# A change to a kernel

A Trainium2 kernel in raw Bass. Each change is traced through the code before it is run; then its result is given, and at the end why.

## The inputs

From the reference program:

~~~python
D_MODEL = 1024
BATCH = 1
SEQ = 256
DEPTH = 2
HEAD_DIM = 64
RET_DIM = D_MODEL // 4
RET_HEADS = RET_DIM // HEAD_DIM
RET_CHUNK = 128
SSD_DIM = D_MODEL // 2
SSD_HEADS = SSD_DIM // HEAD_DIM
SSD_GROUPS = 2
SSD_STATE = 64
SSD_CONV = 4
SSD_CHUNK = 128
SSD_CONV_DIM = SSD_DIM + 2 * SSD_GROUPS * SSD_STATE
SWA_DIM = D_MODEL // 4
SWA_HEADS = SWA_DIM // HEAD_DIM
SWA_KV_HEADS = 2
SWA_KV_DIM = SWA_KV_HEADS * HEAD_DIM
WINDOW = 128
REL_BUCKETS = 32
REL_MAX_DIST = WINDOW
MIX_DIM = RET_DIM + SSD_DIM + SWA_DIM
IN_SIZES = (RET_DIM, RET_DIM, RET_DIM, RET_DIM,
            SSD_DIM, SSD_CONV_DIM, SSD_HEADS,
            SWA_DIM, SWA_KV_DIM, SWA_KV_DIM)
IN_DIM = sum(IN_SIZES)
D_FF = 2816
N_EXPERTS = 8
TOP_K = 2
D_FF_EXPERT = 3584
N_DENSE = (DEPTH + 1) // 2
N_MOE = DEPTH // 2
DEEPNORM_ALPHA = (2 * DEPTH) ** 0.25
DEEPNORM_BETA = (8 * DEPTH) ** -0.25
LN_EPS = 1e-5
CHUNK = 64
N_MEM = 256
MLSTM_HEADS = 4
MLSTM_WIDTH = D_MODEL
QKV_BLOCK = 4
MLSTM_CONV = 4
def setup_inputs(seed=0):
    out = dict(first_inputs(seed))
    for name, value in second_inputs(seed + 1).items():
        if name != "x":
            out[name + "_2"] = value
    return out
def setup_inputs(seed=0):
    import zlib
    import numpy as np
    out = dict(_drawn_inputs(seed))
    spreads = {}
    factors = {'conv_b': 3.517,
     'ssd_norm_w': 2.783,
     'sinks': 7.304,
     'router_b': 4.965,
     'ml_conv_b_2': 3.308,
     'ml_norm_g_2': 6.043,
     'ml_skip_2': 8.0,
     'cv_ln_g_2': 4.883,
     'cv_ln_b_2': 5.718,
     'cv_b_pw_2': 3.518,
     'norm_x_2': 8.0,
     'norm_mem_2': 8.0,
     'norm_ffn_2': 2.706,
     'ffn_b_up_2': 2.691,
     'ffn_dw_b_2': 2.776,
     'final_norm_2': 2.786}
    for name, (base, spread) in spreads.items():
        noise = np.random.default_rng([zlib.crc32(name.encode()), seed]).standard_normal(out[name].shape)
        drawn = base * np.exp(spread * noise) if base else spread * noise
        out[name] = __import__('jax').numpy.asarray(drawn.astype(out[name].dtype))
    for name, factor in factors.items():
        out[name] = (out[name] * factor).astype(out[name].dtype)
    return out
~~~

## The kernel

This version passes the check below. Parts that the changes do not touch are left out, as marked.

~~~python
import math
import numpy as np
import concourse.bass as bass
from concourse import mybir
from contextlib import ExitStack
F32 = mybir.dt.float32
F32R = mybir.dt.float32r
I32 = mybir.dt.int32
ACT = mybir.ActivationFunctionType
ALU = mybir.AluOpType
AX = mybir.AxisListType.X
AP = bass.AP
D = 1024
S = 256
# ... lines 15 to 25 left out
C_ID, C_INV, C_ONE, C_TRI, C_NEG, C_SW = 0, 128, 160, 288, 416, 672
# ... lines 27 to 149 left out
    def up(self, *step):
        self.n += self.unit
        self.total = max(self.total, self.n)
        if step:
            assert self.at.setdefault(step, self.n) == self.n, step
        return self.sem, self.unit
    def __call__(self, *step):
        return self.sem, self.at[step] if counted[0] else 1
    def last(self):
        return self.sem, self.n
# ... lines 160 to 172 left out
def emit_program(nc, ctx, A, out):
# ... lines 174 to 179 left out
    RAW = sb("RAW", [128, NRAW, USZ])
# ... lines 181 to 184 left out
    X = sb("X", [128, 2, D])
    CST = sb("CST", [128, C_HOT])
    PC = sb("PC", [128, 12 * 128])
    AR = sb("AR", [128, ARENA])
    MOD = sb("MOD", [128, 2, 48])
# ... lines 190 to 194 left out
    PS = ctx.enter_context(nc.psum_tensor("PS", [128, 8, 512], F32))
    ident = CST[:, C_ID:C_ID + 128]
    ones = CST[:, C_ONE:C_ONE + 128]
# ... lines 198 to 243 left out
    pe_front, act_front, dve_front = sig("pe_front"), sig("act_front"), sig("dve_front")
    pe_ada, dve_ada = sig("pe_ada"), sig("dve_ada")
# ... lines 246 to 282 left out
    def pcols(name, n, i=0):
        o = pc_at[name] + i
        return PC[:, o:o + n]
    def modc(l, part, c):
        return MOD[:, l, 8 * part + c:8 * part + c + 1]
# ... lines 288 to 297 left out
    ring, slot_of, before, held = [0, 1], [], [], {}
# ... lines 299 to 326 left out
    def load(s, i):
        if before[i] is not None:
            s.wait_ge(*(used if before[i] in whole else lo)(last_use.get(before[i], before[i])))
        elif slot_of[i] in (2, 3):
            s.wait_ge(*dve_ada("step", ADA1 - 1))
            s.wait_ge(*pe_ada("sum", 2))
        elif slot_of[i] == NRAW + 4:
            s.wait_ge(*dve_ada("step", 7))
# ... lines 335 to 375 left out
    def mm_down(t, i, LH, LL, banks, first, last, finished=None):
# ... lines 377 to 449 left out
    def turn(t, parts):
        for d, s_ in parts:
            n = s_.shape[0]
            z = t.transpose(d, s_, ident[0:n, 0:n])
        return z
    XF = ar(0, 8, 256)
    def pe_to_fm(t, tag, src, banks, half=None, order=(0, 1, 2, 3), ready=None):
        for n, cp in enumerate(order):
# ... lines 458 to 464 left out
            turn(t, [(PS[:, b, 256 * ci + 128 * tt:256 * ci + 128 * tt + 128],
                      src[:, tt, 128 * (2 * cp + ci):128 * (2 * cp + ci) + 128])
                     for ci in range(2) for tt in range(2)]).then_inc(*pe_fm.up(tag, cp))
    def keep_clock(t, bank, n):
        for _ in range(n):
            t.matmul(PS[:, bank, 0:256], ident, CST[:, C_ONE:C_ONE + 256], start=True, stop=True)
    def pe_rows_to_fm(t, tag, src, half, free=None, spare=5):
        for tt in range(2):
            if tt:
                keep_clock(t, spare, 3)
            for cp in range(4):
# ... lines 476 to 481 left out
                z = turn(t, [(PS[:, cp, 256 * ci + 128 * tt:256 * ci + 128 * tt + 128],
# ... lines 483 to 505 left out
    def act_fm_biased(a, tag, banks, func, scale, bias, cols=XF):
        for cp in range(4):
            a.wait_ge(*pe_fm(tag, cp))
            for ci in range(2):
                c = 2 * cp + ci
                z = a.activation(cols[:, c, :], fm_bank(banks, cp, ci), func, bias=bias(c), scale=scale(c))
# ... lines 512 to 540 left out
        a.wait_ge(*sv(*step, "plus1"))
        a.activation(w, u, ACT.Ln).then_inc(*sa.up(*step, "ln"))
    def dve_softplus(v, sa, sv, dst, src, sign, tmps, *step, between=(None, None)):
        x, tt, u, w, z = tmps
        v.tensor_scalar(x, src, sign, None, ALU.mult).then_inc(*sv.up(*step, "signed"))
        if between[0]:
            between[0]()
        v.wait_ge(*sa(*step, "exp"))
        v.tensor_scalar(u, tt, 1.0, None, ALU.add).then_inc(*sv.up(*step, "plus1"))
        v.wait_ge(*sv(*step, "plus1"))
        if between[1]:
            between[1]()
        v.wait_ge(*sa(*step, "ln"))
        v.tensor_scalar(u, u, -1.0, None, ALU.add).then_inc(*sv.up())
        v.wait_ge(*sv.last())
        v.tensor_scalar(z, u, 0.0, None, ALU.is_equal).then_inc(*sv.up())
        v.wait_ge(*sv.last())
        v.tensor_tensor(u, u, z, ALU.add).then_inc(*sv.up())
        v.wait_ge(*sv.last())
        v.reciprocal(u, u).then_inc(*sv.up())
        v.tensor_tensor(w, w, tt, ALU.mult).then_inc(*sv.up())
        v.wait_ge(*sv.last())
        v.tensor_tensor(w, w, u, ALU.mult).then_inc(*sv.up())
        v.tensor_tensor(z, z, tt, ALU.mult).then_inc(*sv.up())
        v.wait_ge(*sv.last())
        v.tensor_tensor(w, w, z, ALU.add).then_inc(*sv.up())
        v.wait_ge(*sv.last())
        v.scalar_tensor_tensor(dst, x, 0.0, w, ALU.max, ALU.add).then_inc(*sv.up(*step))
    ADA, ADA_OF, ADA_SUM = [], {}, ((0, 0, 16), (0, 16, 16), (0, 32, 8), (1, 0, 16), (1, 16, 16), (1, 32, 16), (0, 40, 8))
    STAGE = ([ar(8192 + 2048 * i, 2048) for i in range(4)], [RAW[:, 2, 0:1024], RAW[:, 2, 1024:2048]],
             [ar(8192, 2048), ar(10240, 2048)])
    SUMMED = (ar(2304, 2048), RAW[:, 3, :], RAW[:, 3, 0:1024], ar(12288, 2048), ar(14336, 2048), ar(12288, 2048),
              ar(5120, 1024))
    SAME_SUM = {2: 1, 5: 3}
    def ada_plan():
        last, stage_m = {}, [[], [], []]
        def step(n, stage, parts):
            m, slots = len(ADA), STAGE[stage]
            k = len(stage_m[stage])
            ADA.append((n, parts, (0, 4, 0)[stage] + k % len(slots), slots[k % len(slots)],
                        stage_m[stage][k - len(slots)] if k >= len(slots) else None, last.get((n, parts[0][1]))))
            stage_m[stage].append(m)
            last[n, parts[0][1]] = ADA_OF[n] = m
        for k in range(8):
            step(0, 0, ((k, 0, 2048),))
        for k in range(8):
            for c0 in (0, 1024):
                step(1, 1, ((k, c0, 1024),))
        for k in range(8):
            step(2, 1, ((k, 0, 1024),))
        for n in (3, 4, 5):
            for k in range(8):
                step(n, 2, ((k, 0, 2048),))
            for k in ((0,), (2,), (4, 6))[n - 3]:
                step(6, 2, ((k, 0, 1024), (k + 1, 0, 1024)))
    ada_plan()
    ADA1 = 32
    def ada_load(s, m):
        n, parts, sl, slot, prev, _ = ADA[m]
        l, q, _ = ADA_SUM[n]
        k, c0, cols = parts[0]
        if prev is not None:
            s.wait_ge(*dve_ada("step", prev))
        elif m == ADA1:
            s.wait_ge(*dve_res("z", 0, 0, 1))
        o, r = 128 * q + c0, 128 * len(parts)
        s.dma_start(slot.rearrange("p (c n) -> p c n", n=cols) if len(parts) > 1 else slot,
                    A["w_ada"][l][128 * k:128 * k + r, o:o + cols].rearrange("(c p) n -> p c n", p=128) if len(parts) > 1
                    else A["w_ada"][l][128 * k:128 * k + r, o:o + cols]).then_inc(*ada_in[sl].up(m))
    def ada_step(v, m):
        n, parts, sl, slot, _, before_ = ADA[m]
        v.wait_ge(*ada_in[sl](m))
        for i, (k, c0, cols) in enumerate(parts):
            o, src = SUMMED[n][:, c0:c0 + cols], slot[:, cols * i:cols * i + cols]
            if k == 0:
                if n in SAME_SUM:
                    v.wait_ge(*pe_ada("sum", SAME_SUM[n]))
                v.wait_ge(*dve_front("c"))
                z = v.tensor_scalar(o, src, pcol("c", 0), None, ALU.mult)
            else:
# ... lines 621 to 626 stand in the diff
            z = t.matmul(PS[:, bank, at + j:at + j + 128], SUMMED[n][:, 128 * j:128 * j + 128], ones, start=True, stop=True)
        z.then_inc(*pe_ada.up("sum", n))
    def dve_ada_sum(v, n, bank, at=0):
        l, q0, r = ADA_SUM[n]
        v.wait_ge(*pe_ada("sum", n))
        z = v.tensor_tensor(MOD[:, l, q0:q0 + r], PS[:, bank, at:at + r], pcols(f"b_ada{l}", r, q0), ALU.add)
        for q in (8, 16, 32, 40):
            if q0 <= q < q0 + r:
                z.then_inc(*dve_ada.up())
                v.wait_ge(*dve_ada.last())
                z = v.tensor_scalar(MOD[:, l, q:q + 8], MOD[:, l, q:q + 8], 1.0, None, ALU.add)
        z.then_inc(*dve_ada.up("mod", n))
    def sp_front(s):
        s.dma_start(CST[:, 0:C_ONE], A["cst"][:, 0:C_ONE]).then_inc(*cst0.up())
        for m in range(8):
            ada_load(s, m)
            if m == 3:
                s.dma_start(ones, A["cst"][:, C_ONE:C_ONE + 128]).then_inc(*one_in.up())
    def sp_rows(s):
        for k in range(2):
            s.dma_start(X[:, k, :], A["x"][0, 128 * k:128 * k + 128, :]).then_inc(*xin.up())
    def sp_tables(s):
        s.dma_start(CST[:, C_TRI:C_HOT], A["cst"][:, C_TRI:C_HOT]).then_inc(*cst.up())
    def pe_front_program(t):
        t.wait_ge(*cst0.all())
        t.wait_ge(*c_in.all())
        turn(t, [(PS[:, 3, 0:8], PR[0:8, 0, :])]).then_inc(*pe_front.up("c"))
        t.wait_ge(*par0.all())
        turn(t, [(PS[:, 0, 0:128], PR[:, 0, :])]).then_inc(*pe_front.up("param", 0))
        t.wait_ge(*dve_front("posrow"))
        t.matmul(PS[:, 2, 0:80], ONER, SROW, start=True, stop=True)
        for k in range(2):
            z = t.matmul(PS[:, 2, 128 + k:129 + k], POSF[:, 128 * k:128 * k + 128], ONER[:, 0:1], start=True, stop=True)
        z.then_inc(*pe_front.up("small"))
        t.wait_ge(*par.all())
        turn(t, [(PS[:, 1, 0:late_at - 128], PR[0:late_at - 128, 1, :])]).then_inc(*pe_front.up("param", 1))
        t.wait_ge(*hot.all())
        for h in range(4):
            if h == 3:
                t.wait_ge(*act_front("bias", 0))
            t.matmul(PS[:, 4 + h % 3, 0:384], view(relb[0:33, h:h + 1], [0, 128]), HOT[0:33, :], start=True,
# ... lines 668 to 677 stand in the diff
    RB = ar(4352, 4, 384)
    scr = nc.dram_tensor("scr_bias", [4, 128, 384], F32)
    def act_front_program(a):
        for n, (tile, dst, src) in enumerate(row_dmas):
            if tile == 0:
                a.dma_start(dst, src).then_inc(*(par0 if n else c_in).up())
        a.dma_start(POSI, A["positions"]).then_inc(*small.up())
        o = 0
        for src, n in ((A["dt_bias"], 16), (A["a_log"], 16), (A["d_skip"], 16), (A["sinks"], 8), (A["router_b"], 8),
                       (A["ml_b_gate_2"], 16)):
            a.dma_start(SROW[:, o:o + n], AP(src.tensor, src.offset, [[n, 1], [1, n]])).then_inc(*small.up())
            o += n
        for tile, dst, src in row_dmas:
            if tile:
                a.dma_start(dst, src).then_inc(*par.up())
        a.wait_ge(*dve_front("ones"))
        a.dma_start(relb[0:32, :], A["rel_bias"]).then_inc(*hot.up())
        a.dma_start(HOT[0:33, :], A["cst"][0:33, C_HOT:C_N]).then_inc(*hot.up())
        a.wait_ge(*pe_front("param", 0))
        a.activation(PC[:, 8:128], PS[:, 0, 8:128], ACT.Copy).then_inc(*act_front.up("param", 0))
        a.wait_ge(*pe_front("small"))
        a.activation(posf, PS[:, 2, 128:130], ACT.Copy)
        a.activation(view(dtb, [1, 80]), PS[:, 2, 0:80], ACT.Copy).then_inc(*act_front.up("small"))
        a.wait_ge(*act_front.last())
        a.activation(alog, alog, ACT.Exp).then_inc(*act_front.up("alog"))
        a.wait_ge(*pe_front("param", 1))
        a.activation(PC[:, 128:late_at], PS[:, 1, 0:late_at - 128], ACT.Copy).then_inc(*act_front.up("param", 1))
        for h in range(4):
            a.wait_ge(*pe_front("bias", h))
            a.activation(RB[:, h, :], PS[:, 4 + h % 3, 0:384], ACT.Copy).then_inc(*act_front.up("bias", h))
        split_hi(a)
        split_hi(a)
    def act_rotary(a):
        a.wait_ge(*pool_mix("angle"))
        a.activation(SIN, ang, ACT.Sin).then_inc(*act_front.up("sin"))
        a.activation(COS, ang, ACT.Sin, scale=0.5).then_inc(*act_front.up("cos"))
    def act_bias_out(a):
        a.wait_ge(*act_front("bias", 3))
        a.dma_start(scr[:].rearrange("h p n -> p h n"), RB).then_inc(*bias_out.up())
    def act_bias_in(a):
        a.wait_ge(*bias_out.all())
        scr0 = scr[0, 0:1, 0:1]
        for h in range(4):
            a.dma_start(BT[:, h, :], AP(scr0.tensor, h * 128 * 384 + 127, [[383, 128], [1, 256]])).then_inc(*bias_in.up())
    def pool_rotary(g):
        g.wait_ge(*act_front("small"))
        g.wait_ge(*cst0.all())
        for k in range(2):
            z = g.tensor_scalar(ang[:, k, :], CST[:, C_INV:C_INV + 32], posf[:, k:k + 1], None, ALU.mult)
        z.then_inc(*pool_mix.up())
        g.wait_ge(*pool_mix.last())
        magic = 12582912.0
        g.tensor_scalar(kk, ang, 1.0 / (2 * math.pi), magic, ALU.mult, ALU.add).then_inc(*pool_mix.up())
        g.wait_ge(*pool_mix.last())
        g.tensor_scalar(kk, kk, magic, None, ALU.subtract).then_inc(*pool_mix.up())
        c1 = 6.28125
        c2 = float((np.array([2 * math.pi - c1], np.float32).view(np.uint32) & np.uint32(0xFFFFF000)).view(np.float32)[0])
        for cc in (c1, c2, 2 * math.pi - c1 - c2):
            g.wait_ge(*pool_mix.last())
            g.tensor_scalar(turns, kk, cc, None, ALU.mult).then_inc(*pool_mix.up())
            g.wait_ge(*pool_mix.last())
            g.tensor_tensor(ang, ang, turns, ALU.subtract).then_inc(*pool_mix.up())
        g.wait_ge(*pool_mix.last())
        g.tensor_scalar(ang, ang, math.pi, -math.pi, ALU.min, ALU.max).then_inc(*pool_mix.up("angle"))
    def dve_front_program(v):
        v.memset(ONER, 1.0)
        v.memset(relb[0:64, :], 1.0).then_inc(*dve_front.up("ones"))
        v.wait_ge(*pe_front("c"))
        v.tensor_copy(PC[:, 0:8], PS[:, 3, 0:8]).then_inc(*dve_front.up("c"))
        for m in range(8):
            ada_step(v, m)
            if m == 2:
                v.wait_ge(*small.all())
# ... lines 751 to 757 stand in the diff
        v.tensor_tensor(COS, COS, COS, ALU.mult).then_inc(*dve_front.up())
        v.wait_ge(*dve_front.last())
        v.tensor_scalar(COS, COS, -2.0, 1.0, ALU.mult, ALU.add).then_inc(*dve_front.up("rotary"))
    def act_late_params(a, n):
        if n == 0:
            a.wait_ge(*dve_fm(("f", 0), "lo", 3))
            a.dma_start(WR[:, :, :], A["router_w"][0].rearrange("(c p) n -> p c n", p=128)).then_inc(*misc.up())
        for dst, src in late_dmas[n::7]:
            a.dma_start(dst, src).then_inc(*par_late.up())
    def pe_late_params(t, g):
        if g == 0:
            t.wait_ge(*par_late.all())
        if g == 2:
            t.wait_ge(*act_front("late", 0))
        turn(t, [(PS[:, 2 + g % 2, 128 * (i - 4 * g):128 * (i - 4 * g) + r], PR2(i)[0:r, :])
                 for i in range(4 * g, min(4 * g + 4, 10)) for r in (min(128, late_n - 128 * i),)]).then_inc(
            *pe_front.up("late", g))
    def act_late_columns(a, parts):
        for g in parts:
            o, n = late_at + 512 * g, min(512, late_n - 512 * g)
            a.wait_ge(*pe_front("late", g))
            a.activation(PC[:, o:o + n], PS[:, 2 + g % 2, 0:n], ACT.Copy).then_inc(*act_front.up("late", g))
    def pe_rows(t, tag, cols, bank=0):
        for h in range(2):
            turn(t, [(PS[:, bank + h, 128 * c:128 * c + 128], view(cols[:, 4 * h + c:4 * h + c + 1], [0, 128]))
                     for c in range(4)]).then_inc(*pe_res.up("rows", tag, h))
    def act_rows(a, tag, dst, bank=0):
        for h in range(2):
            a.wait_ge(*pe_res("rows", tag, h))
            a.activation(dst[:, 512 * h:512 * h + 512], PS[:, bank + h, :], ACT.Copy).then_inc(*act_res.up("rows", tag, h))
    LNR = ar(2048, 2, 1024)
    GB = ar(4096, 1024)
    TT = ar(0, 2, 1024)
    LG1, LB1 = ar(8960, 1024), ar(13056, 1024)
    def sp_gains(s, l, j):
        for q, nm in enumerate(("ln_g", "ln_b")):
            if (l, j, q) == (1, 0, 1):
                break
            s.dma_start((LG2, LB2)[q] if l + j == 2 else LG1 if l else LNR[:, q, :], AP(A[nm].tensor, A[nm].offset + (2 * l + j) * D, [[0, 128], [1, D]])).then_inc(
                *gains.up(l, j, q))
    def act_residual(a, l, j):
        act_rows(a, (l, j), GB)
    def dve_residual(v, l, j, key, between):
        def normal(k):
            v.wait_ge(*pool_rs("res", l, j, k))
            for nb in range(2):
                xs = X[:, k, 512 * nb:512 * nb + 512]
                v.tensor_scalar(xs, xs, MV[:, k, 0:1], RS[:, k:k + 1], ALU.subtract, ALU.mult).then_inc(
                    *dve_res.up("z" if k else "z0", l, j, nb))
        v.wait_ge(*act_res("rows", (l, j), 1))
        for k in range(2):
            for nb in range(2):
                ns, q = slice(512 * nb, 512 * nb + 512), 2 * k + nb
                if q == 3:
                    normal(0)
                v.wait_ge(*bank_done(key, q))
                v.tensor_tensor(TT[:, k, ns], PS[:, 4 + q, :], GB[:, ns], ALU.mult).then_inc(*dve_res.up("tt", l, j, q))
                v.wait_ge(*dve_res.last())
                v.scalar_tensor_tensor(X[:, k, ns], X[:, k, ns], ALPHA, TT[:, k, ns], ALU.mult, ALU.add).then_inc(
                    *dve_res.up())
                v.wait_ge(*dve_res.last())
                v.bn_stats(STT[:, k, 6 * nb:6 * nb + 6], X[:, k, ns]).then_inc(*dve_res.up())
            v.wait_ge(*dve_res.last())
            v.bn_aggr(MV[:, k, :], STT[:, k, 0:12]).then_inc(*dve_res.up("var", l, j, k))
        between()
        normal(1)
    def dve_gains(v, l, j, k):
        v.wait_ge(*dve_res("z", l, j, 1))
        v.wait_ge(*gains(l, j, 1))
        v.tensor_tensor(X[:, k, :], X[:, k, :], LNR[:, 0, :], ALU.mult).then_inc(*dve_res.up())
        v.wait_ge(*dve_res.last())
        v.tensor_tensor(X[:, k, :], X[:, k, :], LNR[:, 1, :], ALU.add).then_inc(*dve_res.up("x", l, j, k))
    def dve_combine(v, l, j):
        nl, sc, sh = ((0, 32, 24), (1, 8, 0), (1, 32, 24))[2 * l + j]
        v.tensor_tensor(HSC, pcols(f"ln_g{l}{j}", 8), MOD[:, nl, sc:sc + 8], ALU.mult)
        v.tensor_tensor(HSH, pcols(f"ln_b{l}{j}", 8), MOD[:, nl, sc:sc + 8], ALU.mult).then_inc(*dve_res.up())
        v.wait_ge(*dve_res.last())
        v.tensor_tensor(HSH, HSH, MOD[:, nl, sh:sh + 8], ALU.add).then_inc(*dve_res.up("combined", l, j))
    R = ar(6144, 2, 1024)
    SZ = ar(8192, 2, 512)
    XP = ar(9216, 6, 259)
    XC1 = ar(10770, 6, 256)
    QK = ar(12306, 4, 256)
    AVD = ar(13330, 2, 136)
    XS = ar(13602, 2, 512)
    XD = ar(14626, 2, 512)
    QT1 = ar(15650, 4, 256)
    FV, FDT = ar(15650, 256), ar(15906, 256)
    E8 = ar(0, 8, 384)
    RT = ar(3072, 4, 384)
    LG = ar(4608, 4, 384)
    PT1 = ar(9216, 4, 384)
    O8, O8s = ar(15650, 8, 64), ar(16162, 8, 64)
    m8, v8 = SMT[:, 0:8], SMT[:, 8:16]
    DTt, AA, T8, U8, CS, CSN = [SMT[:, 16 + 16 * i:32 + 16 * i] for i in range(6)]
    m4 = SMT[:, 112:116]
    mx, ng, den, ek = [SMT[:, 128 + 8 * i:136 + 8 * i] for i in range(4)]
    def halves(a):
        return a.rearrange("p (t h) -> p t h", t=2)
    def pe_mixer1(t, l):
        if l == 0:
            t.wait_ge(*xin.all())
# ... lines 860 to 865 stand in the diff
        ready = lambda q: dve_fm(("h", l), "lo", q)
        rows = lambda j, k: pe_gemm_blk(t, f"in{l}r{j}", k, X1H, X1L, [0, 1], ready)
        def turn_x(c):
            if c > 1:
                t.wait_ge(*act_mix("xs", l, c - 2))
            turn(t, [(PS[:, 4 + c % 2, 128 * tt:128 * tt + 128], XC1[:, c, 128 * tt:128 * tt + 128])
                     for tt in range(2)]).then_inc(*pe_mix.up("xs", l, c))
        def turn_qk(cp):
            t.wait_ge(*dve_mix("lg", l, 2 * cp))
            turn(t, [(PS[:, 6 + cp, 256 * ci + 128 * tt:256 * ci + 128 * tt + 128],
                      R[:, tt, 128 * (2 * cp + ci):128 * (2 * cp + ci) + 128])
                     for ci in range(2) for tt in range(2)]).then_inc(*pe_mix.up("qt", l, cp))
        def ret_scores(h):
            b, pr, ch = 6 + h % 2, slice(64 * (h % 2), 64 * (h % 2) + 64), h // 2
            t.wait_ge(*(act_mix("qt", l, 1) if h < 2 else dve_mix("ret", l, h - 2)))
            t.matmul(PS[:, b, 0:256], QT1[pr, 2 + ch, 0:128], QT1[pr, ch, :], start=True, stop=True)
            t.matmul(PS[:, b, 256:384], QT1[pr, 2 + ch, 128:256], QT1[pr, ch, 128:256], start=True, stop=True).then_inc(
                *pe_mix.up("ret", l, h))
        def logits(h):
            b, base, kv = LGB[h], 64 * (h % 2), h // 2
            kc, pr = 2 if base == 64 * kv else 3, slice(base, base + 64)
            if h == 0:
                t.wait_ge(*act_mix("ks", l))
            if h == 1:
                t.wait_ge(*dve_mix("cs", l))
            if h == 3:
                t.wait_ge(*act_mix("v", l))
            t.matmul(PS[:, b, 0:128], QK[pr, h // 2, 0:128], QK[pr, kc, 0:128], start=True, stop=True)
            t.matmul(PS[:, b, 128:384], QK[pr, h // 2, 128:256], QK[pr, kc, :], start=True, stop=True).then_inc(
                *pe_mix.up("lg", l, h))
        def decay(h):
            b = 4 + h % 2
            col = lambda k: view(AA[:, 8 * k + h:8 * k + h + 1], [0, 128])
            t.wait_ge(*(dve_mix("e8", l, h - 2) if h > 1 else act_mix("xs", l, 2 + h)))
            t.matmul(PS[:, b, 0:128], col(0), tri, start=True, stop=True)
            t.matmul(PS[:, b, 128:256], col(0), ones, start=True, stop=False)
            t.matmul(PS[:, b, 128:256], col(1), tri, start=False, stop=True).then_inc(*pe_mix.up("e8", l, h))
        def turn_probs(h):
            b = 2 + h % 2
            if h == 0:
                t.wait_ge(*dve_mix("den", l))
            if h == 1 and l == 0:
                t.wait_ge(*dve_ada("mod", 1))
            if h > 1:
                t.wait_ge(*act_mix("pt", l, h - 2))
            turn(t, [(PS[:, b, 128 * i:128 * i + 128], LG[:, h, 128 * i:128 * i + 128]) for i in range(3)]).then_inc(
                *pe_mix.up("pt", l, h))
        def cb(g):
            pr = slice(64 * g, 64 * g + 64)
            t.wait_ge(*dve_mix("e8", l, 6 + g))
            t.matmul(PS[:, 4 + g, 0:256], XC1[pr, 4, 0:128], XC1[pr, 5, :], start=True, stop=True)
            t.matmul(PS[:, 4 + g, 256:384], XC1[pr, 4, 128:256], XC1[pr, 5, 128:256], start=True, stop=True).then_inc(
                *pe_mix.up("cb", l, g))
        chunks = CH[f"in{l}x"]
        dt = CH[f"in{l}dt"][0]
        t.wait_ge(*lo(dt))
        t.wait_ge(*lo(chunks[0]))
        for q in range(4):
            t.wait_ge(*ready(q))
            z = mm_fm(t, dt, 6, X1H, X1L, 0, (2 * q, 2 * q + 1))
            if q == 3:
                z.then_inc(*used.up(dt))
            z = mm_fm_both(t, chunks[0], 4, X1H, X1L, (2 * q, 2 * q + 1))
        z.then_inc(*used.up(chunks[0]))
        def turn_dt():
            t.wait_ge(*act_ev(f"in{l}dt", 0))
            turn(t, [(PS[:, 3, 8 * k:8 * k + 8], FDT[0:8, 128 * k:128 * k + 128]) for k in range(2)]).then_inc(
                *pe_mix.up("dt", l))
        for j, i in enumerate(chunks[1:], 1):
            t.wait_ge(*lo(i))
            if j == 2:
                t.wait_ge(*act_ev(f"in{l}x", 0))
            mm_fm(t, i, 4 + j % 2, X1H, X1L, 0, range(4))
            if j == 1 and l == 0:
                turn_dt()
            mm_fm(t, i, 4 + j % 2, X1H, X1L, 0, range(4, 8))
            if j == 1 and l == 1:
                turn_dt()
            mm_fm(t, i, 4 + j % 2, X1H, X1L, 1, range(8)).then_inc(*used.up(i))
        pe_gemm_fm(t, f"in{l}q", X1H, X1L, [6], ready)
# ... lines 946 to 948 left out
        t.matmul(PS[:, 3, 8:16], ones, AA[:, 0:8], start=True, stop=False)
# ... lines 950 to 960 left out
        turn(t, [(PS[:, 2, 128 * k:128 * k + 128], FV[:, 128 * k:128 * k + 128]) for k in range(2)]).then_inc(
# ... lines 962 to 989 left out
        if l == 0:
            t.wait_ge(*dve_mix("lg", l, 1))
            pe_ada_sum(t, 1, 3)
# ... lines 993 to 1013 left out
        def turn_mix(cp):
            t.wait_ge(*dve_mix(("swa", "retout", "ssd", "ssd")[cp], l))
            turn(t, [(PS[:, MIX_BANKS[cp], 256 * ci + 128 * tt:256 * ci + 128 * tt + 128],
# ... lines 1017 to 1033 left out
        t.wait_ge(*dve_ada("mod", 4 if l else 1))
        pe_rows(t, (l, 0), MOD[:, l, 16:24])
# ... lines 1036 to 1052 left out
        if l == 1:
# ... lines 1054 to 1056 left out
            t.wait_ge(*dve_ada("mod", 5))
            pe_rows(t, "gate", MOD[:, 1, 40:48])
        else:
            pe_ada_sum(t, 2, 2)
# ... lines 1061 to 1071 left out
    def act_mixer1(a, l):
# ... lines 1073 to 1099 left out
        if l == 0:
            a.wait_ge(*dve_ada("mod", 0))
# ... lines 1102 to 1155 left out
        for h in range(4):
            a.activation(LG[:, h, 0:128], LG[:, h, 0:128], ACT.Exp, bias=ng[:, h:h + 1], accum_out=den[:, h:h + 1])
            z = a.activation(LG[:, h, 128:384], LG[:, h, 128:384], ACT.Exp, bias=ng[:, 4 + h:5 + h],
# ... lines 1159 to 1194 left out
    def dve_mixer1(v, l):
# ... lines 1196 to 1240 left out
        def rotate():
# ... lines 1242 to 1246 left out
            v.wait_ge(*act_front("sin"))
# ... lines 1248 to 1271 left out
        v.wait_ge(*act_front("alog"))
# ... lines 1273 to 1302 left out
        v.tensor_reduce(mx[:, 0:4], LG[:, :, 0:128], AX, ALU.max)
        v.tensor_reduce(mx[:, 4:8], LG[:, :, 128:384], AX, ALU.max).then_inc(*dve_mix.up())
# ... lines 1305 to 1330 left out
        if l == 0:
            dve_ada_sum(v, 1, 3)
# ... lines 1333 to 1347 left out
        v.tensor_reduce(m8, po, AX, ALU.add).then_inc(*dve_mix.up())
# ... lines 1349 to 1355 left out
        v.tensor_reduce(v8, O8s, AX, ALU.add).then_inc(*dve_mix.up())
# ... lines 1357 to 1393 left out
        if l == 0:
            split_lo(v)
            dve_ada_sum(v, 2, 2)
        def last_sum():
            if l == 0:
                v.wait_ge(*dve_ada("mod", 2))
# ... lines 1400 to 1456 left out
    def sp_memory(s):
        s.wait_ge(*dve_ada("step", len(ADA) - 1))
# ... lines 1459 to 1465 left out
    def pe_memory(t):
        t.wait_ge(*dve_two("normed", 1, "mem"))
        t.wait_ge(*act_res("rows", (0, 1), 1))
        for cp in range(4):
            if cp > 1:
                t.wait_ge(*act_front("late", (1, 2)[cp - 2]))
            turn(t, [(PS[:, MEM_BANKS[cp], 256 * ci + 128 * tt:256 * ci + 128 * tt + 128],
# ... lines 1473 to 1519 left out
    def pe_ffn1(t):
        def done(n, p):
            if n in (9, 18, 30):
                t.wait_ge(*act_ffn("ffn", "silu", p - 1))
                pe_ada_sum(t, 2 + n // 9, 2 * ((p + 1) % 2))
            if n == 30:
                pe_ada_sum(t, 6, 2 * ((p + 1) % 2), 16)
        def before_end(q):
            if q == 2:
                t.wait_ge(*dve_ada("mod", 5))
# ... lines 1530 to 1532 left out
                pe_rows(t, (0, 1), MOD[:, 0, 40:48])
        pe_rows_to_fm(t, ("f", 0), X, lambda tt, nb: dve_res("z" if tt else "z0", 0, 0, nb))
        pe_ffn(t, "ffn", ("f", 0), lambda p: act_ffn("ffn", "silu", p) if p not in (2, 5) else dve_ada("mod", 3 + p // 3),
# ... lines 1536 to 1561 left out
    def dve_ffn1(v):
        def done(n, p):
            split_lo(v)
            if n in (9, 18):
                dve_ada_sum(v, 2 + n // 9, 2 * ((p + 1) % 2))
# ... lines 1567 to 1595 left out
        dve_ada_sum(v, 6, 2, 16)
        dve_ada_sum(v, 5, 2)
# ... lines 1598 to 1617 left out
    def pe_router(t):
# ... lines 1619 to 1623 left out
        def turn_rows(tt):
            for cp in range(4):
# ... lines 1626 to 1629 left out
                turn(t, [(PS[:, cp, 256 * ci + 128 * tt:256 * ci + 128 * tt + 128],
# ... lines 1631 to 1652 left out
        t.matmul(PS[:, 1, 8:16], ones, RK[:, 0, :], start=True, stop=False)
        t.matmul(PS[:, 1, 8:16], tri, RK[:, 1, :], start=False, stop=True)
        t.matmul(PS[:, 1, 16:24], ones, RK[:, 0, :], start=True, stop=False)
        t.matmul(PS[:, 1, 16:24], ones, RK[:, 1, :], start=False, stop=True).then_inc(*pe_moe.up("ranked"))
        pe_key_part(t, i, cols, 5, 1, range(4, 8)).then_inc(*used.up(i))
    def act_router(a):
        a.wait_ge(*dve_res("combined", 1, 0))
        for tt in range(2):
            for cp in range(2 * tt, 4):
                a.wait_ge(*pe_moe("xf", tt, cp))
                for ci in range(2):
                    c = 2 * cp + ci
                    z = a.activation(XFR[:, c, 128 * tt:128 * tt + 128], PS[:, cp, 256 * ci + 128 * tt:256 * ci + 128 * tt + 128],
                                     ACT.Identity, bias=HSH[:, c:c + 1], scale=HSC[:, c:c + 1])
# ... lines 1667 to 1669 left out
    def dve_router(v):
# ... lines 1671 to 1702 left out
        v.tensor_reduce(RK, CMP, AX, ALU.add).then_inc(*dve_moe.up())
        v.wait_ge(*dve_moe.last())
        v.tensor_scalar(RK, RK, 1.5, None, ALU.is_lt).then_inc(*dve_moe.up("picked"))
        v.tensor_reduce(m1, LGT, AX, ALU.max).then_inc(*dve_moe.up())
# ... lines 1707 to 1719 left out
        v.tensor_reduce(CNT[:, 0:1], PS[:, 1, 16:24], AX, ALU.max).then_inc(*dve_moe.up())
# ... lines 1721 to 1723 left out
    def dve_gates(v):
# ... lines 1725 to 1727 left out
        v.tensor_reduce(den2, GG, AX, ALU.add).then_inc(*dve_moe.up())
# ... lines 1729 to 1735 left out
    def act_scaled_bias(a):
        a.wait_ge(*bias_row.all())
        a.activation(LB1, LB1, ACT.Copy, scale=ALPHA).then_inc(*act_moe.up("bias"))
# ... lines 1739 to 1742 left out
    def dve_scaled_bias(v, k):
        v.wait_ge(*act_moe("bias"))
        v.wait_ge(*dve_moe("scaled", k))
        v.tensor_tensor(X[:, k, :], X[:, k, :], LB1, ALU.add).then_inc(*dve_moe.up("x", k))
    def dve_select(v, x):
        s_ = x % 2
        if x > 1:
            v.wait_ge(*pe_moe("turn", x - 2))
# ... lines 1751 to 1781 left out
    def pe_turn(t, x):
        t.wait_ge(*(dve_moe("gather", x + 1, 1) if x < 7 else dve_moe("scatter", 6, 3)))
        turn(t, [(PS[:, 7, 128 * k:128 * k + 128], PP[:, x % 2, k, :]) for k in range(2)]).then_inc(*pe_moe.up("turn", x))
    def act_turn(a, x):
        a.wait_ge(*pe_moe("turn", x))
        if x > 0:
            a.wait_ge(*pe_moe("scatter", x - 1, 3))
        a.activation(PPT[:, :], PS[:, 7, 0:256], ACT.Copy).then_inc(*act_moe.up("turn", x))
    def scatter_bank(x, q):
        return q if x == 7 else 7
    def pe_scatter(t, x, q):
        k, ns = q // 2, slice(512 * (q % 2), 512 * (q % 2) + 512)
        if q == 0 or (x, q) == (7, 1):
            t.wait_ge(*dve_moe("ylo", x, q if x == 7 else 1))
            t.wait_ge(*act_moe("turn", x))
# ... lines 1797 to 1877 left out
    def pe_turn_hidden(t, n):
# ... lines 1879 to 1881 left out
        turn(t, [(PS[:, 4, 128 * j:128 * j + 128], HFm[:, n % 2, 128 * j:128 * j + 128]) for j in range(4)]).then_inc(
# ... lines 1883 to 2026 left out
    def sp_rest(s):
        s.wait_ge(*dve_moe("y", 7, 1))
        i = 0
        for x in range(NEXP):
            for b_ in range(7):
                for nm in ("expert_w_gate", "expert_w_up"):
                    for _, src in u_blk(A[nm][0, x], 512 * b_, 512 * b_ + 512, ""):
# ... lines 2034 to 2037 left out
                for _, src in u_tm(A["expert_w_down"][0, x], 4 * b_, 4 * b_ + 4, ""):
# ... lines 2039 to 2042 left out
    def pe_rest_body(t):
        t.wait_ge(*dve_moe("y", 7, 1))
        i = 0
        for x in range(NEXP):
# ... lines 2047 to 2054 left out
            turn(t, [(PS[:, 2, 128 * k:128 * k + 128], G1[:, k, :]) for k in range(2)]).then_inc(*pe_rest.up("turn", x))
            t.wait_ge(*act_rest("turn", x))
            for b_ in range(7):
# ... lines 2058 to 2068 left out
                turn(t, [(PS[:, 3, 128 * j:128 * j + 128], H1[:, 128 * j:128 * j + 128]) for j in range(4)]).then_inc(
# ... lines 2070 to 2088 left out
    def act_rest_body(a):
        a.wait_ge(*dve_moe("y", 7, 1))
        for x in range(NEXP):
# ... lines 2092 to 2095 left out
            a.wait_ge(*pe_rest("turn", x))
            a.activation(GT1, PS[:, 2, 0:256], ACT.Copy).then_inc(*act_rest.up("turn", x))
# ... lines 2098 to 2194 left out
    def pe_layer2(t, l):
# ... lines 2196 to 2290 left out
        t.matmul(PS[:, 2, 8:16], ones, SPF[:, 0:8], start=True, stop=False)
        t.matmul(PS[:, 2, 8:16], tri, SPF[:, 8:16], start=False, stop=True).then_inc(*pe_two.up("cumsum", l))
        def gate_rows():
            t.wait_ge(*dve_two("g", l))
            turn(t, [(PS[0:4, 3, 128 * k:128 * k + 128], Gc[:, 4 * k:4 * k + 4]) for k in range(2)]).then_inc(
                *pe_two.up("grow", l))
        def highest(hs):
            for h in hs:
                if h == 2:
                    t.wait_ge(*dve_two("norm", l))
                t.matmul(PS[:, 3 - h // 2, 256 * (h % 2):256 * (h % 2) + 256], view(ident[0:4, h:h + 1], [0, 128]), MR,
# ... lines 2302 to 2304 left out
        turn(t, [(PS[:, 2, 16 + 4 * k:20 + 4 * k], MR[:, 128 * k:128 * k + 128]) for k in range(2)]).then_inc(
# ... lines 2306 to 2308 left out
        def values():
            t.wait_ge(*dve_two("weights", 3, l))
            for h in range(4):
                t.matmul(PS[:, 2, h:h + 128], EE[:, h, 0:128], ones, start=True, stop=True)
            for h in range(4):
                t.matmul(PS[:, 2, 4 + h:132 + h], EE[:, h, 128:256], ones, start=True, stop=False)
                z = t.matmul(PS[:, 2, 4 + h:132 + h], EE[:, h, 256:384], ones, start=False, stop=True)
# ... lines 2316 to 2352 left out
        for cp in range(4):
            t.wait_ge(*dve_two("tap", 2 * cp, 30, l))
            t.wait_ge(*dve_two("tap", 2 * cp + 1, 30, l))
            turn(t, [(PS[:, FOUR[cp], 256 * tt + 128 * ci:256 * tt + 128 * ci + 128],
# ... lines 2357 to 2381 left out
        for h in range(4):
# ... lines 2383 to 2386 left out
            turn(t, [(PS[:, b, 256 * n_ + 128 * k:256 * n_ + 128 * k + 128],
# ... lines 2388 to 2410 left out
    def act_layer2(a, l):
        places = fm_places(l)
        def ev_bias(key, j, dst, func, name, off, pad=0):
            a.wait_ge(*used(CH[key][j]))
            for ci in range(2):
                c = 2 * j + ci
                z = a.activation(dst(c) if callable(dst) else dst[:, c, pad:pad + 256],
                                 PS[:, places[key, j][0], 256 * ci:256 * ci + 256], func, bias=pcol(name, off + c))
# ... lines 2419 to 2439 left out
        def first_taps(j):
            a.wait_ge(*dve_two("glu", j, l))
            for c in (2 * j, 2 * j + 1):
                z = a.activation(UC[:, c, :], UP[:, c, 0:256], ACT.Identity, bias=pcol(f"cv_dw_b{l}", c),
# ... lines 2444 to 2456 left out
        for j in range(4):
            ev_bias(f"in2{l}m", j, XM, ACT.Identity, f"b_in{l}", 0, 3)
            a.wait_ge(*act_ev(f"in2{l}m", j))
            for c in (2 * j, 2 * j + 1):
                z = a.activation(XC[:, c, :], XM[:, c, 0:256], ACT.Identity, bias=pcol(f"ml_conv_b{l}", c),
# ... lines 2462 to 2552 left out
        for _ in range(3):
# ... lines 2554 to 2561 left out
        for h in range(4):
            a.wait_ge(*dve_two("xmax", h, l))
            for k in range(2):
                z = a.activation(P4[:, h, 256 * k:256 * k + 256], PS[:, 4 + h, 256 * k:256 * k + 256], ACT.Exp,
                                 bias=ngx[:, 2 * h + k:2 * h + k + 1], scale=0.0625,
# ... lines 2567 to 2576 left out
        for _ in range(3):
# ... lines 2578 to 2588 left out
        for p in range(N_PAIRS):
            for q, nm in ((0, "g"), (1, "u")):
# ... lines 2591 to 2593 left out
                for ci in range(2):
                    z = a.activation(PD[:, p % 2, 2 * q + ci, 2:258], PS[:, (p % 2) * 2 + q, 256 * ci:256 * ci + 256],
                                     ACT.Identity, bias=pcol(f"ffn_b_up{l}", 22 * q + 2 * p + ci))
# ... lines 2597 to 2607 left out
    def dve_layer2(v, l):
# ... lines 2609 to 2807 left out
        for _ in range(3):
# ... lines 2809 to 2813 left out
        for _ in range(4):
            split_lo(v)
        def highest(h):
            v.wait_ge(*pe_two("xs", h, l))
            v.tensor_reduce(mxx[:, 2 * h:2 * h + 2], PS[:, 4 + h, :].rearrange("p (k n) -> p k n", k=2), AX,
# ... lines 2819 to 2842 left out
        for _ in range(3):
# ... lines 2844 to 3085 left out
~~~

## The check

Each version is built for the chip and then run in the instruction-level simulator with its race detector on. The run must end, and the outputs must be finite and agree with the reference within bounds. A version can fail by a data race, a semaphore race, a deadlock, NaN or inf, wrong values, a read of memory that it has not written, or a refusal by the build. The simulator fills memory that was never written with NaN and refuses most reads of bytes that still belong to an earlier tile. The race detector takes semaphore waits and drains, with what follows from them, as order. Queue order serves between TensorE's matmuls and transposes, except in the row-tile case below; on another engine it does not order a compute instruction's write after an earlier compute instruction's read, whatever the distance. It also counts as data races, when nothing orders them, two engines on one PSUM bank and 32-partition quadrant, reads included; two matmuls from different row tiles of one tiling mode into one bank and quadrant; and two Pool instructions in which different Q7 cores both read or both write the same 16 partitions, the cores being counted from each operand's start partition. A wait on an engine's compute instruction covers its earlier compute instructions. Most reads of SBUF or PSUM bytes last written under another tensor's name are refused, padding included.

## Change 1, to the kernel above

~~~diff
--- before.py
+++ after.py
@@ -621,6 +621,25 @@
                 v.wait_ge(*(dve_ada.last() if i else dve_ada("step", before_)))
                 z = v.scalar_tensor_tensor(o, src, pcol("c", k), o, ALU.mult, ALU.add)
             z.then_inc(*(dve_ada.up("step", m) if i + 1 == len(parts) else dve_ada.up()))
+    def pe_ada_first(t):
+        acc = SUMMED[0]
+        t.wait_ge(*dve_ada("step", ADA_OF[0]))
+        for q, b in ((0, 6), (1, 2)):
+            turn(t, [(PS[:, b, 128 * j:128 * j + 128], acc[:, 512 * q + 128 * j:512 * q + 128 * j + 128])
+                     for j in range(4)]).then_inc(*pe_ada.up("turn", 0, q))
+        for j in range(8):
+            z = t.matmul(PS[:, 7, j:j + 128], acc[:, 1024 + 128 * j:1152 + 128 * j], ones, start=True, stop=True)
+        z.then_inc(*pe_ada.up("sum", 0))
+    def dve_ada_first(v):
+        for q, b in ((0, 6), (1, 2)):
+            v.wait_ge(*pe_ada("turn", 0, q))
+            v.tensor_reduce(MOD[:, 0, 4 * q:4 * q + 4], PS[:, b, :].rearrange("p (a n) -> p a n", a=4), AX,
+                            ALU.add).then_inc(*dve_ada.up("sum", 0, q))
+        v.wait_ge(*dve_ada.last())
+        v.tensor_tensor(MOD[:, 0, 0:8], MOD[:, 0, 0:8], pcols("b_ada0", 8, 0), ALU.add)
+        v.wait_ge(*pe_ada("sum", 0))
+        v.scalar_tensor_tensor(MOD[:, 0, 8:16], PS[:, 7, 0:8], 1.0, pcols("b_ada0", 8, 8), ALU.add, ALU.add).then_inc(
+            *dve_ada.up("mod", 0))
     def pe_ada_sum(t, n, bank, at=0):
         t.wait_ge(*dve_ada("step", ADA_OF[n]))
         for j in range(ADA_SUM[n][2]):
@@ -668,10 +687,10 @@
                      stop=True).then_inc(*pe_front.up("bias", h))
         for m in (5, 6):
             t.wait_ge(*dve_ada("step", m))
-            for _ in range(10):
+            for _ in range(5):
                 t.matmul(PS[:, 3, 0:128], ident, ident, start=True, stop=True)
         t.wait_ge(*one_in.all())
-        pe_ada_sum(t, 0, 7)
+        pe_ada_first(t)
     ang = ar(2048, 2, 32)
     kk = ar(2112, 2, 32)
     turns = ar(2176, 2, 32)
@@ -751,7 +770,7 @@
                 v.tensor_copy(POSF, POSI).then_inc(*dve_front.up("posrow"))
         split_lo(v)
         v.wait_ge(*act_front("param", 0))
-        dve_ada_sum(v, 0, 7)
+        dve_ada_first(v)
         split_lo(v)
     def dve_cosine(v):
         v.wait_ge(*act_front("cos"))
@@ -860,6 +879,8 @@
             t.wait_ge(*act_front("bias", 3))
         if l == 0:
             pe_to_fm(t, ("h", 0), X, FIRST_BANKS)
+            for _ in range(14):
+                t.matmul(PS[:, 3, 0:128], ident, ident, start=True, stop=True)
         else:
             pe_rows_to_fm(t, ("h", 1), X, lambda tt, nb: dve_res("z" if tt else "z0", 0, 1, nb),
                           lambda cp: act_fm("mem", MEM_BANKS.index(cp)))
~~~

### Trace

1. The diff, hunk by hunk.
 - Hunk 1 adds `pe_ada_first`. It makes 4+4 transposes of `SUMMED[0]` columns 0..1023 into PSUM banks 6 and 2, with signals `("turn",0,0)` and `("turn",0,1)`. It then makes 8 matmuls into bank 7 columns 0..134 with signal `("sum",0)`.
 - Hunk 1 also adds `dve_ada_first`. It makes two reduces of banks 6 and 2 into `MOD[:,0,0:8]`, an in-place bias add, and one `scalar_tensor_tensor` from bank 7 into `MOD[:,0,8:16]` with signal `("mod",0)`.
 - Hunk 2 cuts the bank 3 filler matmuls from 10 to 5 at each of steps 5 and 6 and replaces `pe_ada_sum(t, 0, 7)`.
 - Hunk 3 replaces `dve_ada_sum(v, 0, 7)`.
 - Hunk 4 adds 14 filler matmuls into bank 3 after `pe_to_fm(t, ("h", 0), ...)` when l is 0.

2. Arithmetic of the new sum. For q=0, j=0 the transpose puts `acc[:, 0:128]` transposed into bank 6 columns 0..127. Row m then holds `acc[k, m]` over the 128 values of k. The reduce over the innermost axis of `(a n)`, a=4, gives the sum over partitions of column 128j+m in `MOD[:, 0, j]`. For q=1, j=3 the source is columns 896..1023 and the target is `MOD[:,0,7]`. In bank 7, matmul j writes columns j..j+127. Column j is last written by matmul j itself, since matmul j+1 starts one column higher. Columns 0..7 therefore end with the sums of columns 1024+128j, the last being `acc[:, 1920:2048]`. The scalar form gives (PS + 1.0) + bias, which is the old add followed by the +1 for q=8. Values close.

3. Operand legality. The transposes are fp32 into fp32 PSUM, four 128-column pieces filling one bank. Each reduce has one PSUM input and an SBUF output. The `scalar_tensor_tensor` has one tensor input in PSUM and `pcols` in SBUF. The Trainium skill's PSUM page allows at most one PSUM tensor input for VectorE, and that holds.

4. Source and bias ordering. `t.wait_ge(*dve_ada("step", ADA_OF[0]))` names step 7, the last of the eight steps of sum 0, so all of `SUMMED[0]` is complete. `ident` was waited for through `cst0.all()`, and `ones` through `one_in.all()`. The `b_ada0` columns are read after `v.wait_ge(*act_front("param", 0))`, as the removed sum read them; where `pc_at` puts them is left out. `v.wait_ge(*dve_ada.last())` separates the two reduces from the in-place add. The final signal `("mod",0)` comes on a later DVE instruction, and a wait on it covers the add.

5. Does an earlier reader still hold bank 2? Its earlier user is the "small" group, read by ACT in the two activations ending in `act_front.up("small")`. PE waits `act_front("bias", 0)` at h=3. That ACT instruction comes after "small", so the wait covers those reads. Closed.

6. Does an earlier reader still hold bank 6? The bias loop writes `PS[:, 4 + h % 3, 0:384]`. That is h=0 bank 4, h=1 bank 5, h=2 bank 6, h=3 bank 4. ACT reads the same bank with `a.activation(RB[:, h, :], PS[:, 4 + h % 3, 0:384], ACT.Copy)`, so its h=2 trip reads bank 6 on all 128 partitions, columns 0..383. The new first transposes write bank 6 columns 0..511 on all partitions. The bytes overlap.

7. Is there an order from ACT's h=2 read to those transposes? After the bias loop, PE performs these waits:
 - `act_front("bias", 0)` at h=3, which covers ACT only up to trip 0. Trip 2 is later.
 - `dve_ada("step", 5)`, step 6, `one_in.all()`, then step 7.
 No later `act_front` wait stands before `pe_ada_first`; the lines from the bias loop to it are all printed in the second hunk. The wait on `bias` 3 stands in `pe_mixer1`, afterwards.

8. Could step 7 imply it through DVE? `ada_step` waits for `ada_in[sl](m)`, for `dve_front("c")` and for earlier DVE steps. `SAME_SUM` has no entry for n=0. The m==2 branch waits for `small.all()`, DMAs that ACT issued before any bias read. DVE's `act_front("param", 0)` wait stands after step 7, and names an ACT instruction ahead of the bias trips anyway. On the SP side, loads 4..7 reuse slots after `dve_ada("step", prev)` with prev 0..3, and `one_in` is an SP load with no ACT wait. None of these chains touches ACT bias trip 2. The wait for trip 2 runs the other way: ACT waits on `pe_front("bias", 2)`. Nothing orders the read before the overwrite.

9. The same gap reaches DVE. Its reduce of bank 6 waits only `pe_ada("turn", 0, 0)`, so ACT's bias 2 read and DVE's read are also two engines on one bank and quadrant with no order. The Trainium skill's PSUM page counts such pairs as collisions, reads included. The old code used bank 7 here, which the bias trips never touch, so the wait on bias 0 alone was enough.

10. Bank 3 fillers. The five at each of steps 5 and 6 in the front program keep the existing place: DVE's read of `PS[:, 3, 0:8]` for "c" precedes the waited step 5. The fourteen in `pe_mixer1` follow `pe_to_fm`. Whether `FIRST_BANKS` includes bank 3 is left out, so a clash with ACT reads there cannot be settled. Likewise, whether `pe_to_fm` rewrites bank 2 or 6 before the DVE reduces depends on left-out lines.

11. Deadlock check. PE's turns need step 7, which DVE reaches without any of the new PE signals. DVE then needs turns 0 and 1 and sum 0, which PE issues with no further wait in `pe_ada_first`. There is no cycle.

12. Weighing. The arithmetic, the legality and the wait graph hold. The first fault is bank 6: the transposes of q=0 overwrite the bias columns of head 2, ordered after ACT's trip 0 read only. In time the weight loads probably make ACT finish earlier, but the detector takes semaphore order, and none exists on any schedule. The forecast is a data race between PE writing and ACT reading bank 6.

Verdict before the run: it fails with a data race (chance of passing: 5 in 100).

### Result

The version failed with a data race.

~~~text
PsumBankConflict: PSUM bank conflict (core 0): PE WRITE(PS) and the earlier Activation READ(PS) both use PSUM bank 6, partitions 0-31, and nothing orders them: the earlier instruction is Activation instruction #25 and engine PE is only synchronized with Activation instructions through #23.
Prior Instruction I-1029 : ACT Activation wait:S[pe_front]>=7 out=[dt.float32@AR_set+5120:[[16680, 128], [1, 384]]] in=[dt.float32@PS_set+3072:[[4096, 128], [1, 384]], 0, 1, 0] func=ActivationFunctionType.Copy  update:S[act_front]++1
Current Instruction I-5441 :  PE Matmult wait:S[dve_ada]>=8 out=[dt.float32@PS_set+3072:[[4096, 128], [1, 128]]] in=[dt.float32@CST_set:[[2048, 128], [1, 128]], dt.float32@AR_set+2304:[[16680, 128], [1, 128]]] start_tensor_calc=True stop_tensor_calc=True is_transpose=True tile_size=(128, 128) tile_position=(0, 0) 
~~~

## Trying a fix

Steps 6 and 7 found it: Activation #25 is the bias trip for head 2 (`AR_set+5120` is `RB` 4352 + 2·384), and #23 is trip 0. `PS_set+3072` is bank 6. The repair tried makes PE wait for trip 2, which also closes step 9.

~~~diff
--- before.py
+++ after.py
@@ -624,4 +624,5 @@
     def pe_ada_first(t):
         acc = SUMMED[0]
+        t.wait_ge(*act_front("bias", 2))
         t.wait_ge(*dve_ada("step", ADA_OF[0]))
         for q, b in ((0, 6), (1, 2)):
~~~

The wait orders both the transposes and, through `turn` 0, the DVE reduce after Activation #25. It closes no cycle, since ACT's trip 2 needs only bias matmuls that PE has already issued. Banks 2 and 7 need nothing more from ACT. The remaining risk is hidden: `FIRST_BANKS` may contain bank 2, 3 or 6, where `pe_to_fm` or the fourteen fillers could meet an unordered read. Chance of passing: 77 in 100.

The patched version passed the check.

The run confirms that order behind bias trip 2 closes the race and that the wait brings no deadlock; the patched version was not run on a chip. The patch cures the fault and keeps every hunk, the fourteen fillers included. It gives up only the freedom of `pe_ada_first` to start before ACT's head 2 copy ends. The forecast's doubt about `FIRST_BANKS` rested on left-out lines; the pass clears it for the check.

## Why change 1 failed

The deciding rule is the check's: two engines on one PSUM bank and quadrant need an order, which a wait on an earlier loop trip does not give. The removed sum used bank 7, which the bias trips never touch. The Trainium skill's PSUM page says the hardware does not arbitrate such a meeting, raises `PSUM_COLLISION`, and readers mostly get wrong data. Whether the two overlap on a chip depends on whether ACT lags behind the weight steps; not run.

The trace in hindsight. Steps 6 to 8 decided it: the h=2 trip in bank 6, the bias 0 wait, and the search for another chain. Step 2 calls (PS + 1.0) + bias the old add followed by the +1; the old code formed (PS + bias) + 1.0, so the two agree only up to fp32 rounding. Step 7 places the bias 0 wait after the bias loop; it stands inside it, at h=3, which changes nothing. Step 9 claims more than the printed lines show: before its reduce DVE also runs `split_lo(v)`, whose body is left out, and ACT's `split_hi(a)` calls come after the bias trips, so a wait in `split_lo` could order DVE after the bias 2 read. The failing run stopped before that pair and does not settle it; the patched version orders it in any case, because PE waits for bias 2 before signalling the turn. Step 10 rested on left-out lines (`FIRST_BANKS`, the body of `pe_to_fm`); the patched version, which keeps all the fillers in bank 3 and the reduces of banks 2 and 6, settles those doubts for the check. Step 12's "probably make ACT finish earlier" is a guess about timing.

To carry over. When a change moves PE output to another PSUM bank, list the last access, read or write, that every other engine makes to that bank in the quadrants written. Check that PE is ordered after that access, by a wait on it or on a later compute instruction or drain of its engine, or by a chain of waits through another engine. A wait on trip 0 does not cover trip 2.
